# A change to a kernel

A Trainium2 kernel in Tile. Each change is traced through the code before it is run; then its result is given, and at the end why.

## The inputs

From the reference program:

~~~python
D_MODEL = 1024
BATCH = 1
SEQ = 512
DEPTH = 2
N_MEM = 256
BLOCK_Q = 128
MIX_WIDTH = D_MODEL
MEM_WIDTH = D_MODEL // 4
MAIN_WIDTH = MIX_WIDTH - MEM_WIDTH
MEM_HEADS = 4
MEM_DIM = MEM_WIDTH // MEM_HEADS
MLA_V = 64
MLA_HEADS = MAIN_WIDTH // MLA_V
MLA_NOPE = 64
MLA_ROPE = 32
MLA_QK = MLA_NOPE + MLA_ROPE
Q_LORA = 384
KV_LORA = 256
ROPE_THETA = 10000.0
MAX_POS_OFFSET = 4096
FOX_DIM = 64
FOX_HEADS = MAIN_WIDTH // FOX_DIM
EPS = 1e-6
N_A = (DEPTH + 1) // 2
N_B = DEPTH // 2
A_IN = Q_LORA + KV_LORA + MLA_ROPE + MEM_WIDTH + MIX_WIDTH
B_IN = 3 * MAIN_WIDTH + FOX_HEADS + MEM_WIDTH + MIX_WIDTH
DEPTH_2 = 1
CHUNK = 64
SSD_HEADS = 16
SSD_HEAD_DIM = 64
SSD_INNER = SSD_HEADS * SSD_HEAD_DIM
SSD_GROUPS = 2
SSD_STATE = 128
SSD_CONV = 4
SSD_SCAN_CHUNK = CHUNK
CONV_DIM = SSD_INNER + 2 * SSD_GROUPS * SSD_STATE
SB_HEADS = 16
SB_HEAD_DIM = 64
SB_INNER = SB_HEADS * SB_HEAD_DIM
SB_BLOCK = 128
N_BRANCH = 2
IN_COLS = sum(IN_SIZES)
_drawn_inputs = setup_inputs
def setup_inputs(seed=0):
    out = dict(first_inputs(seed))
    for name, value in second_inputs(seed + 1).items():
        if name != "x":
            out[name + "_2"] = value
    return out
def setup_inputs(seed=0):
    import zlib
    import numpy as np
    out = dict(_drawn_inputs(seed))
    spreads = {}
    factors = {'norm_post': 4.422,
     'mem_norm': 7.424,
     'q_norm_a': 6.038,
     'kv_norm_a': 3.917,
     'b_gate_2': 46.847,
     'conv_b_2': 17.932,
     'd_skip_2': 139.691,
     'norm_pre_2': 4.692,
     'dt_bias_2': 2.819,
     'a_log_2': 3.979,
     'ssd_norm_2': 23.935,
     'norm_post_2': 7.132}
    for name, (base, spread) in spreads.items():
        noise = np.random.default_rng([zlib.crc32(name.encode()), seed]).standard_normal(out[name].shape)
        drawn = base * np.exp(spread * noise) if base else spread * noise
        out[name] = __import__('jax').numpy.asarray(drawn.astype(out[name].dtype))
    for name, factor in factors.items():
        out[name] = (out[name] * factor).astype(out[name].dtype)
    return out
~~~

## The kernel

This version passes the check below. Parts that the changes do not touch are left out, as marked.

~~~python
from contextlib import ExitStack
import numpy as np
import concourse.bass as bass
import concourse.tile as tile
from concourse import mybir
from concourse._compat import with_exitstack
F32 = mybir.dt.float32
F32R = mybir.dt.float32r
I32 = mybir.dt.int32
AF = mybir.ActivationFunctionType
ALU = mybir.AluOpType
AX = mybir.AxisListType
S = 512
D = 1024
M = 256
KT = 8
P = 128
EPS = 1e-6
BIG = float(2.0 ** 100)
OFF = {0: 0, 1: 512, 3: 896, 2: 1024}
BANKS = ((0, 512), (512, 512), (1024, 256))
NPK = 1280
SV = {}
# ... lines 24 to 31 left out
NSV = _n
CT = {}
# ... lines 34 to 40 left out
NCT = _n
@with_exitstack
def tile_kernel(ctx: ExitStack, tc: tile.TileContext, I, out, tap=None):
    nc = tc.nc
    V, A, G, T, SY = nc.vector, nc.scalar, nc.gpsimd, nc.tensor, nc.sync
    cp = ctx.enter_context(tc.tile_pool(name="cp", bufs=1))
    wp = ctx.enter_context(tc.tile_pool(name="wp", bufs=3))
    pg = ctx.enter_context(tc.tile_pool(name="pg", bufs=55))
    wk = ctx.enter_context(tc.tile_pool(name="wk", bufs=2))
    sm = ctx.enter_context(tc.tile_pool(name="sm", bufs=4))
    ps = ctx.enter_context(tc.tile_pool(name="ps", bufs=2, space=bass.MemoryType.PSUM))
    uid = [0]
    def nm(s):
        uid[0] += 1
        return f"{s}{uid[0]}"
    def page(dt=F32):
        return pg.tile([P, S], dt, tag="page", name=nm("page"))
    def tmp(dt=F32):
        return wk.tile([P, S], dt, tag="tmp", name=nm("tmp"), bufs=6)
    def bank(tag, bufs):
        return ps.tile([P, 512], F32, tag=tag, name=nm(tag), bufs=bufs)
    def pj():
        return bank("pj", 2)
    def at():
        return bank("at", 5)
    def pvb():
        return bank("pv", 1)
    def small(n=4, dt=F32):
        return sm.tile([P, n], dt, tag=f"small{n}", name=nm("sm"), bufs=12)
    def mm(o, l, r, start, stop, skip=False):
        if skip:
            T.matmul(o, l, r, start=start, stop=stop, skip_group_check=True)
        else:
            T.matmul(o, l, r, start=start, stop=stop)
    def tt(o, a, b, op, eng=None):
        (eng or V).tensor_tensor(o, a, b, op=op)
    def stt(o, a, s, b, op0, op1):
        V.scalar_tensor_tensor(o, a, s, b, op0=op0, op1=op1)
    def hi(o, a, scale=1.0):
        A.activation(o, a, AF.Copy, scale=scale)
    def lo(o, a, h, scale=None, eng=None):
        if scale is None:
            tt(o, a, h.bitcast(F32), ALU.subtract, eng)
        else:
            stt(o, a, scale, h.bitcast(F32), ALU.mult, ALU.subtract)
    ct = cp.tile([P, NCT], F32, name="ct")
    sv = cp.tile([P, NSV], F32, name="sv")
    def svc(name, k=0):
        c = SV[name] + k
        return sv[:, c:c + 1]
    def c_(name, w):
        c = CT[name]
        return ct[:, c:c + w]
    def load_h(src):
        ts_ = [page() for _ in range(KT)]
        for k in range(KT):
            SY.dma_start(ts_[k], src[:, k * S:(k + 1) * S])
        return ts_
    hT = load_h(I["x"])
    SY.dma_start(sv, I["sv"])
    SY.dma_start(ct, I["ct"])
    pos_i = wk.tile([P, S], I32, tag="tmp", name="pos_i", bufs=6)
    SY.dma_start(pos_i, I["pos"])
    memT = [page() for _ in range(4)]
    for k in range(4):
        SY.dma_start(memT[k], I["mem"][:, k * S:(k + 1) * S])
    ident = c_("ident", P)
    cmask = c_("cmask", S)
    ones = cp.tile([P, P], F32, name="ones")
    G.memset(ones, 1.0)
    zeros = cp.tile([P, 64], F32, name="zeros")
    G.memset(zeros, 0.0)
    identR = cp.tile([P, P], F32R, name="identR")
    A.activation(identR, ident, AF.Copy)
    sbmaskR = cp.tile([P, P], F32R, name="sbmaskR")
    A.activation(sbmaskR, c_("sbmask", P), AF.Copy)
    negtriR = cp.tile([P, P], F32R, name="negtriR")
    A.activation(negtriR, c_("negtri", P), AF.Copy)
    negoneR = cp.tile([P, P], F32R, name="negoneR")
    A.activation(negoneR, ones, AF.Copy, scale=-1.0)
    VZ = []
    for i in range(3):
        pair = []
        for w in range(2):
            t = cp.tile([P, 4, 192], F32R, name=f"vz{i}_{w}")
# ... lines 126 to 129 left out
    def vz_next():
        v = VZ[vzi[0] % 3]
        vzi[0] += 1
        return v
    def vz_out(t, j0, nj):
        return t.rearrange("p j (a b) -> p j a b", b=64)[:, j0:j0 + nj, 0:3:2, :]
    wcount = [0]
    def wunit(src, n=1024):
        raw = wp.tile([P, 1024], F32, tag="wr", name=nm("wr"), bufs=3)
        h = wp.tile([P, 1024], F32R, tag="wh", name=nm("wh"), bufs=2)
        l = wp.tile([P, 1024], F32R, tag="wl", name=nm("wl"), bufs=2)
        SY.dma_start(raw[:, :n], src)
        hi(h[:, :n], raw[:, :n])
        wcount[0] += 1
        lo(l[:, :n], raw[:, :n], h[:, :n], eng=G if wcount[0] % 3 else V)
        return h, l
    def fm(po, w, X, nk=KT, base=0, stride=P, m=P, n=S):
        h, l = w
        XH, XL = X
        for k in range(nk):
            mm(po[:m, :n], h[:, base + k * stride: base + k * stride + m], XH[k][:, :n], k == 0, False)
        for k in range(nk):
            mm(po[:m, :n], l[:, base + k * stride: base + k * stride + m], XH[k][:, :n], False, False)
        for k in range(nk):
            mm(po[:m, :n], h[:, base + k * stride: base + k * stride + m], XL[k][:, :n], False, k == nk - 1)
    def proj(src, X, n=S):
        po = pj()
        fm(po, wunit(src), X, n=n)
        return po
    def rnorm(ss, n, ntok):
        nb = ntok // P
        po = pj()
        for j in range(nb):
            mm(po[:, j:j + 1], ss[:, j * P:(j + 1) * P], ones[:, 0:1], True, True)
        v = small(4)[:, :nb]
        V.tensor_scalar(v, po[:, :nb], 1.0 / n, EPS, op0=ALU.mult, op1=ALU.add)
        yi = small(4, I32)[:, :nb]
        V.tensor_scalar(yi, v.bitcast(I32), 1, None, op0=ALU.logical_shift_right)
        y = small(4, I32)[:, :nb]
        V.tensor_scalar(y, yi, -1.0, 1597463007.0, op0=ALU.mult, op1=ALU.add)
        y = y.bitcast(F32)
        for _ in range(3):
            a = small(4)[:, :nb]
            tt(a, y, y, ALU.mult)
            b = small(4)[:, :nb]
            stt(b, a, -0.5, v, ALU.mult, ALU.mult)
            y2 = small(4)[:, :nb]
            stt(y2, b, 1.5, y, ALU.add, ALU.mult)
            y = y2
        return y
    def bcast(r, ntok):
        nb = ntok // P
        d = tmp()
        d3 = d.rearrange("p (j q) -> p j q", q=P)[:, :nb]
        tt(d3, ident.unsqueeze(1).to_broadcast([P, nb, P]), r.unsqueeze(2).to_broadcast([P, nb, P]), ALU.mult)
        po = pj()
        mm(po[:, :ntok], ones, d[:, :ntok], True, True)
        return po
    def sumsq(tiles, ntok=S, src_psum=None):
        ss = None
        for t in tiles:
            q = tmp()
            A.activation(q[:, :ntok], t, AF.Square)
            if ss is None:
                ss = q
            else:
                tt(ss[:, :ntok], ss[:, :ntok], q[:, :ntok], ALU.add)
        return ss
    def normed(tiles, rb, gname, ntok=S):
        XH, XL = [], []
        for k, t in enumerate(tiles):
            f = tmp()[:, :ntok]
            stt(f, t, svc(gname, k), rb[:, :ntok], ALU.mult, ALU.mult)
            h, l = page(F32R), page(F32R)
            hi(h[:, :ntok], f)
            lo(l[:, :ntok], f, h[:, :ntok], eng=G if k % 2 else V)
            XH.append(h)
            XL.append(l)
        return XH, XL
    def q_stack(po, scale=1.0):
        t = wk.tile([P, 2, S], F32R, tag="qs", name=nm("qs"), bufs=2)
        hi(t[0:64, 0], po[0:64], scale)
        hi(t[64:128, 1], po[64:128], scale)
        stt(t[64:128, 0], po[0:64], scale, t[0:64, 0].bitcast(F32), ALU.mult, ALU.subtract)
        stt(t[0:64, 1], po[64:128], scale, t[64:128, 1].bitcast(F32), ALU.mult, ALU.subtract)
        return t
    def k_dup(po, n=S, scale=None):
        hl = wk.tile([P, 2, S], F32R, tag="hl", name=nm("hl"), bufs=1)
        t = wk.tile([P, 2, 2, S], F32R, tag="kd", name=nm("kd"), bufs=2)
        hi(hl[:, 0, :n], po[:, :n], scale or 1.0)
        lo(hl[:, 1, :n], po[:, :n], hl[:, 0, :n], scale=scale)
        for a in range(2):
            for b in range(2):
                SY.dma_start(t[64 * b:64 * b + 64, a, :, :n].bitcast(F32), hl[64 * a:64 * a + 64, :, :n].bitcast(F32))
        return t
    def v_tm(srcs, X, nj, ncol_half=4):
        ws = [wunit(s) for s in srcs]
        XH, XL = X
        slots = [vz_next(), vz_next()]
        for j0 in range(0, nj, 2):
            po = pj()
            for j in (j0, j0 + 1):
                o = po[:, (j - j0) * 256:(j - j0) * 256 + 256]
                tk = slice(j * P, (j + 1) * P)
                for ps_, (x, wi) in enumerate(((XH, 0), (XH, 1), (XL, 0))):
                    for k in range(KT):
                        w = ws[k // 4][wi][:, (k % 4) * 256:(k % 4) * 256 + 256]
                        mm(o, x[k][:, tk], w, ps_ == 0 and k == 0, ps_ == 2 and k == KT - 1)
            p4 = po.rearrange("p (j a b) -> p j a b", j=2, b=64)
            for p2 in range(2):
                zh, zl = slots[p2]
                src = p4[:, :, 2 * p2:2 * p2 + 2, :]
                hi(vz_out(zh, j0, 2), src)
                lo(vz_out(zl, j0, 2), src, vz_out(zh, j0, 2))
        return slots
    def softmax_T(scores, scale, causal):
        mx, nb, l, rl = small(4), small(4), small(4), small(4)
        if causal:
            p3, p02, p1 = page(), page(), page()
            pt = (p02[:, 0:128], p1[:, 0:256], p02[:, 128:512], p3)
        else:
            p01, p23 = page(), page()
            pt = (p01[:, :M], p01[:, M:], p23[:, :M], p23[:, M:])
        sb = None
        for i in (3, 2, 1, 0) if causal else range(4):
            n = (i + 1) * P if causal else M
            if causal:
                if i != 0:
                    sb = at()
                if i == 2:
                    s2 = sb
                sp = (s2[:, 384:512] if i == 0 else sb[:, :n])
            else:
                if i % 2 == 0:
                    sb = at()
                sp = sb[:, (i % 2) * M:(i % 2) * M + M]
            scores(i, sp, n)
            p = pt[i]
            if causal:
                V.tensor_tensor_reduce(p, sp, cmask[:, S - n:], op0=ALU.add, op1=ALU.max,
                                       accum_out=mx[:, i:i + 1], scale=1.0, scalar=-3.0e38)
                src = p
            else:
                V.tensor_reduce(mx[:, i:i + 1], sp, axis=AX.X, op=ALU.max)
                src = sp
            V.tensor_scalar(nb[:, i:i + 1], mx[:, i:i + 1], -scale, None, op0=ALU.mult)
            A.activation(p, src, AF.Exp, bias=nb[:, i:i + 1], scale=scale, accum_out=l[:, i:i + 1])
            V.reciprocal(rl[:, i:i + 1], l[:, i:i + 1])
            V.tensor_scalar(p, p, rl[:, i:i + 1], None, op0=ALU.mult)
        PH, PL = [], []
        if causal:
            groups = (((2,), 2, 256), ((1, 3), 1, 512), ((0,), 0, 512))
        else:
            groups = (((0,), 0, 512), ((1,), 1, 512))
        for js, bi, w in groups:
            tb = at()
            for j in js:
                for i in range(j if causal else 0, 4):
                    c = OFF[j] + (i - j) * P - bi * 512 if causal else i * P
                    T.transpose(tb[:, c:c + P], pt[i][:, j * P:(j + 1) * P], ident)
            h, l2 = page(F32R), page(F32R)
            hi(h[:, :w], tb[:, :w])
            lo(l2[:, :w], tb[:, :w], h[:, :w])
            PH.append(h)
            PL.append(l2)
        if causal:
            PH.reverse()
            PL.reverse()
        return PH, PL
    def pv_acc(pv, vz, a, PH, PL, causal, first, last):
        zh, zl = vz
        js = range(4) if causal else range(2)
        seq = []
        for j in js:
            if causal:
                bi, c, w, q0 = OFF[j] // 512, OFF[j] % 512, S - j * P, j * P
            else:
                bi, c, w, q0 = j, 0, S, 0
            vs = slice(64 * a, 64 * a + P)
            for z, p in ((zh, PH), (zl, PH), (zh, PL)):
                seq.append((pv[:, q0:q0 + w], z[:, j, vs], p[bi][:, c:c + w]))
        for n, (o, l, r) in enumerate(seq):
            mm(o, l, r, first and n == 0, last and n == len(seq) - 1)
    def gated(pv, sg2):
        f = tmp()
        stt(f, pv, 0.5, sg2, ALU.mult, ALU.mult)
        h, l = page(F32R), page(F32R)
        hi(h, f)
        lo(l, f, h, eng=G)
        return h, l
    def silu2(po, o=None):
        t = tmp()
        A.activation(t, po, AF.Tanh, scale=0.5)
        o = o or page()
        stt(o, t, 1.0, po, ALU.add, ALU.mult)
        return o
    pos_f = tmp()
    V.tensor_copy(pos_f, pos_i)
    rope = []
    for w in ("a", "b"):
# ... lines 330 to 332 left out
        V.tensor_scalar(kk, u, 12582912.0, None, op0=ALU.add)
        V.tensor_scalar(kk, kk, 12582912.0, None, op0=ALU.subtract)
# ... lines 335 to 341 left out
        if w == "a":
            G.memset(r[0:64], 1.0)
        else:
            G.memset(r[64:128], 1.0)
        rope.append(r)
    mem_t = [memT[k // 2][:, (k % 2) * M:(k % 2) * M + M] for k in range(KT)]
    ss = sumsq(mem_t, M)
    rb = bcast(rnorm(ss, D, M), M)
    mn = [page(F32R) for _ in range(8)]
    MX = tuple([mn[4 * w + k // 2][:, (k % 2) * M:(k % 2) * M + M] for k in range(KT)] for w in range(2))
    for k in range(KT):
        f = tmp()[:, :M]
        stt(f, mem_t[k], svc("memn", k), rb[:, :M], ALU.mult, ALU.mult)
        hi(MX[0][k], f)
        lo(MX[1][k], f, MX[0][k])
    hsave = [tc.dram_tile([P, KT * S], F32, name=f"hsave{i}") for i in range(2)]
    def residual(X, wsrc, gname, src, dst):
        os, ss = [], None
        hT = load_h(src)
        for n in range(KT):
            po = proj(wsrc[n], X)
            o = page()
            A.activation(o, po, AF.Copy)
            q = tmp()
            A.activation(q, po, AF.Square)
            if ss is None:
                ss = q
            else:
                tt(ss, ss, q, ALU.add)
            os.append(o)
        rb = bcast(rnorm(ss, D, S), S)
        for k in range(KT):
            stt(os[k], os[k], svc(gname, k), rb, ALU.mult, ALU.mult)
            tt(os[k], hT[k], os[k], ALU.add)
            SY.dma_start(dst[:, k * S:(k + 1) * S], os[k])
        return os
    def prenorm(hT, gname):
        ss = sumsq(hT)
        rb = bcast(rnorm(ss, D, S), S)
        return normed(hT, rb, gname)
    def mem_attention(layer, qsrc, X, Y, sg):
        km = []
        for p2 in range(2):
            po = proj(I["wm"][layer * 4 + p2], MX, n=M)
            km.append(k_dup(po, M))
        vm = v_tm([I["wm"][layer * 4 + 2], I["wm"][layer * 4 + 3]], MX, 2)
        for p2 in range(2):
            qs = q_stack(proj(qsrc[p2], X))
            pv = pvb()
            for a in range(2):
                def scores(i, sp, n):
                    mm(sp, qs[:, a, i * P:(i + 1) * P], km[p2][:, a, 0, :M], True, False)
                    mm(sp, qs[:, a, i * P:(i + 1) * P], km[p2][:, a, 1, :M], False, True)
                PH, PL = softmax_T(scores, 0.125, False)
                pv_acc(pv, vm[p2], a, PH, PL, False, a == 0, a == 1)
            Y[6 + p2] = gated(pv, sg[6 + p2])
    X = prenorm(hT, "pre0")
    if tap:
        for k in range(KT):
            tap(f"xa{k}", X[0][k].bitcast(F32))
    cq = []
    for n in range(3):
        o = page()
        A.activation(o, proj(I["wa"][n], X), AF.Copy)
        cq.append(o)
    ckv = []
    for n in range(2):
        o = page()
        A.activation(o, proj(I["wa"][3 + n], X), AF.Copy)
        ckv.append(o)
    po = pj()
    fm(po, wunit(I["wkr"], 512), X, stride=64, m=64)
    kr = tmp()
    tt(kr[0:64], po[0:64], rope[1][0:64], ALU.mult)
    po = pj()
    mm(po, c_("fold", P)[0:64], kr[0:64], True, True)
    krh = [page(F32R), page(F32R)]
    hi(krh[0], po)
    lo(krh[1], po, krh[0])
    def k_slots():
        kt = [wk.tile([P, 2, 2, S], F32R, tag="kd", name=f"ks{i}", bufs=2) for i in range(2)]
        return [kt[i // 2][:, i % 2] for i in range(4)]
    sg = [silu2(proj(I["wa"][7 + n], X)) for n in range(8)]
    Y = [None] * 8
    mem_attention(0, [I["wa"][5], I["wa"][6]], X, Y, sg)
    KS = k_slots()
    for i in range(4):
        r = slice(64, 128) if i % 2 == 0 else slice(0, 64)
        for w in range(2):
            SY.dma_start(KS[i][r, w].bitcast(F32), krh[w][r].bitcast(F32))
    cqn = normed(cq, bcast(rnorm(sumsq(cq), 384, S), S), "qn")
    ckvn = normed(ckv, bcast(rnorm(sumsq(ckv), 256, S), S), "kvn")
    sc_a = float(np.float32(96 ** -0.5))
    for g in range(3):
        wkv = wunit(I["wkvu"][g])
        slots = [vz_next(), vz_next()]
        for j0 in (0, 2):
            po = pj()
            for j in (j0, j0 + 1):
                o = po[:, (j - j0) * 256:(j - j0) * 256 + 256]
                tk = slice(j * P, (j + 1) * P)
# ... lines 443 to 452 left out
        for p2 in range(2):
# ... lines 454 to 463 left out
            for a in range(2):
                po = pj()
                fm(po, wq, cqn, nk=3, base=a * 384)
                f = tmp()
                tt(f, po, rope[a], ALU.mult)
                qs = wk.tile([P, 2, S], F32R, tag="qs", name=nm("qa"), bufs=2)
                hi(qs[:, 0], f)
                lo(qs[:, 1], f, qs[:, 0], eng=G)
                ks = KS[(2 * pr + a) % 4]
                def scores(i, sp, n):
                    q = slice(i * P, (i + 1) * P)
                    mm(sp, qs[:, 0, q], ks[:, 0, :n], True, False)
                    mm(sp, qs[:, 0, q], ks[:, 1, :n], False, False)
                    mm(sp, qs[:, 1, q], ks[:, 0, :n], False, True)
                PH, PL = softmax_T(scores, sc_a, True)
                pv_acc(pv, slots[p2], a, PH, PL, True, a == 0, a == 1)
            Y[pr] = gated(pv, sg[pr])
    hT = residual(([y[0] for y in Y], [y[1] for y in Y]), [I["wo"][n] for n in range(8)], "post0", I["x"], hsave[0])
    if tap:
        for k in range(KT):
            tap(f"ha{k}", hT[k])
    def softplus(z, rows):
        e, u, p_ = tmp()[:rows], tmp()[:rows], tmp()[:rows]
        V.tensor_scalar(e, z, 40.0, None, op0=ALU.min)
        A.activation(e, e, AF.Exp)
        A.activation(u, e, AF.Ln, bias=1.0)
        tt(u, u, z, ALU.max)
        V.tensor_scalar(p_, e, -1.0 / 6, None, op0=ALU.mult)
        for cst in (1.0 / 5, -1.0 / 4, 1.0 / 3, -1.0 / 2, 1.0):
            stt(p_, p_, cst, e, ALU.add, ALU.mult)
        m = wk.tile([P, S], I32, tag="tmp", name=nm("msk"), bufs=6)[:rows]
        V.tensor_scalar(m, e, 0.0625, None, op0=ALU.is_lt)
        V.copy_predicated(u, m, p_)
        return u
    X = prenorm(hT, "pre1")
    po = pj()
    fm(po, wunit(I["wf"], 96), X, stride=12, m=12)
    z = tmp()
    V.tensor_scalar(z[:12], po[:12], svc("bf")[:12], -1.0, op0=ALU.add, op1=ALU.mult)
    sp_ = softplus(z[:12], 12)
    fc = tmp()
    V.tensor_tensor_scan(fc[:12], sp_, sp_, 0.0, ALU.add, ALU.bypass)
    FR, FB = page(F32R), page()
    A.activation(FR, c_("frow", 1).to_broadcast([P, S]), AF.Copy)
    V.tensor_copy(FB, c_("fcol", 1).to_broadcast([P, S]))
    hi(FR[0:12], fc[:12])
    lo(FR[32:44], fc[:12], FR[0:12])
    A.activation(FB[64:76], FR[0:12].bitcast(F32), AF.Copy, scale=-1.0)
    A.activation(FB[96:108], FR[32:44].bitcast(F32), AF.Copy, scale=-1.0)
    sg = [silu2(proj(I["wb"][20 + n], X)) for n in range(8)]
    Y = [None] * 8
    mem_attention(1, [I["wb"][18], I["wb"][19]], X, Y, sg)
    for g in range(3):
        slots = v_tm([I["wb"][12 + 2 * g], I["wb"][13 + 2 * g]], X, 4)
        for p2 in range(2):
            pr = g * 2 + p2
            kd = k_dup(proj(I["wb"][6 + pr], X))
            qs = q_stack(proj(I["wb"][pr], X), 0.125)
            pv = pvb()
            for a in range(2):
                hd = 2 * pr + a
                fl = tmp(F32R)
                V.tensor_scalar(fl, FB, c_("fsel", 12)[:, hd:hd + 1], None, op0=ALU.mult)
                def scores(i, sp, n):
                    q = slice(i * P, (i + 1) * P)
                    mm(sp, qs[:, a, q], kd[:, a, 0, :n], True, False)
                    mm(sp, qs[:, a, q], kd[:, a, 1, :n], False, False)
                    mm(sp, fl[:, q], FR[:, :n], False, True)
                PH, PL = softmax_T(scores, 1.0, True)
                pv_acc(pv, slots[p2], a, PH, PL, True, a == 0, a == 1)
            Y[pr] = gated(pv, sg[pr])
    hT = residual(([y[0] for y in Y], [y[1] for y in Y]), [I["wo"][8 + n] for n in range(8)], "post1", hsave[0], hsave[1])
    if tap:
        for k in range(KT):
            tap(f"hb{k}", hT[k])
    X = prenorm(hT, "pre2")
    WC = I["wc"]
    po = pj()
    fm(po, wunit(I["wdt"], 128), X, stride=16, m=16)
    z = tmp()
    V.tensor_scalar(z[:16], po[:16], svc("dtb")[:16], None, op0=ALU.add)
    dt = softplus(z[:16], 16)
    na = small(1)
    A.activation(na[:16], svc("alog")[:16], AF.Exp)
    da = tmp()
    V.tensor_scalar(da[:16], dt, na[:16], -1.0, op0=ALU.mult, op1=ALU.mult)
    AR = [page() for _ in range(3)]
# ... lines 551 to 553 left out
    AHL = [page(F32R) for _ in range(3)]
    for (base, w), t in zip(BANKS, AHL):
# ... lines 556 to 558 left out
    sel = cp.tile([P, 16], F32R, name="sel")
# ... lines 560 to 564 left out
    nA = cp.tile([P, 4, 16], F32, name="nA")
    A.activation(nA, tb[:, 0:64].rearrange("p (j h) -> p j h", h=16), AF.Copy, scale=-1.0)
    dtT = cp.tile([P, 4, 16], F32, name="dtT")
    V.tensor_copy(dtT, tb[:, 64:128].rearrange("p (j h) -> p j h", h=16))
    cvh = cp.tile([P, 60], F32, name="cvh")
    V.tensor_scalar(cvh, sv[:, SV["convw"]:SV["convw"] + 60], 0.5, None, op0=ALU.mult)
    def conv(n):
        po = proj(WC[8 + n], X)
        acc = tmp()
        A.activation(acc, po, AF.Identity, bias=cvh[:, 48 + n:49 + n], scale=cvh[:, n * 4 + 3:n * 4 + 4])
        for d in (1, 2, 3):
            stt(acc[:, d:], po[:, :S - d], cvh[:, n * 4 + 3 - d:n * 4 + 4 - d], acc[:, d:], ALU.mult, ALU.add)
        t = tmp()
        A.activation(t, acc, AF.Tanh)
        o = page()
        stt(o, t, 1.0, acc, ALU.add, ALU.mult)
        return o
    BC = []
# ... lines 583 to 586 left out
        lo(l, o, h, eng=G)
        BC.append((h, l))
    GM = []
    for g in range(2):
        (bh, bl), (chh, cl) = BC[g], BC[2 + g]
        gm = [page() for _ in range(3)]
        for js, base, w in (((0,), 0, 512), ((1, 3), 512, 512), ((2,), 1024, 256)):
            tb = at()
            for j in js:
# ... lines 596 to 600 left out
                mm(o, bl[:, q], chh[:, j * P:], False, True)
            A.activation(gm[base // 512][:, :w], tb[:, :w], AF.Copy)
        for j in range(4):
            b = gm[OFF[j] // 512][:, OFF[j] % 512:OFF[j] % 512 + P]
            G.affine_select(b, b, pattern=[[1, P]], compare_op=ALU.is_ge, fill=0.0, base=0, channel_multiplier=-1)
        GM.append(gm)
    xs = [conv(n) for n in range(8)]
    sz = [silu2(proj(WC[n], X)) for n in range(8)]
    if tap:
        tap("dt", dt)
        tap("dtT", dtT)
        tap("nA", nA)
        for k in range(KT):
            tap(f"xs{k}", xs[k])
    gy = []
    for g in range(4):
        slots = [vz_next(), vz_next()]
        for j0 in (0, 2):
# ... lines 619 to 632 left out
        for p2 in range(2):
            pr = 2 * g + p2
            pv = pvb()
            for a in range(2):
                hd = 2 * pr + a
                PH, PL = [], []
                for js, bi, w in (((0,), 0, 512), ((1, 3), 1, 512), ((2,), 2, 256)):
# ... lines 640 to 647 left out
                    tt(e, e, GM[hd // 8][bi][:, :w], ALU.mult, G if bi else V)
                    h, l = page(F32R), page(F32R)
                    hi(h[:, :w], e)
                    lo(l[:, :w], e, h[:, :w], eng=V if bi else G)
                    PH.append(h)
                    PL.append(l)
                pv_acc(pv, slots[p2], a, PH, PL, True, a == 0, a == 1)
            y = tmp()
            stt(y, xs[pr], svc("dskip", pr), pv, ALU.mult, ALU.add)
            stt(sz[pr], y, 0.5, sz[pr], ALU.mult, ALU.mult)
    if tap:
        for k in range(KT):
            tap(f"gy{k}", sz[k])
    YH, YL = [], []
    for g in range(2):
        ts_ = sz[4 * g:4 * g + 4]
        rb = bcast(rnorm(sumsq(ts_), 512, S), S)
        for k in range(4):
            f = tmp()
            stt(f, ts_[k], svc("ssdn", 4 * g + k), rb, ALU.mult, ALU.mult)
            h, l = page(F32R), page(F32R)
            hi(h, f)
            lo(l, f, h, eng=G)
            YH.append(h)
            YL.append(l)
    bgh = cp.tile([P, 16], F32, name="bgh")
    V.tensor_scalar(bgh, sv[:, SV["bgate"]:SV["bgate"] + 16], 0.5, None, op0=ALU.mult)
    m1 = []
    for n in range(8):
        t = tmp()
        A.activation(t, proj(WC[52 + n], X), AF.Tanh, bias=bgh[:, n:n + 1], scale=0.5)
        po = proj(I["wp"][n], (YH, YL))
        o = page()
        stt(o, t, 1.0, po, ALU.add, ALU.mult)
        m1.append(o)
    ob = []
    A.preload_act_table_set("natural_log_exp_and_others")
    for g in range(4):
        slots = v_tm([WC[36 + 2 * g], WC[37 + 2 * g]], X, 4)
        for p2 in range(2):
            pr = 2 * g + p2
            qd = k_dup(proj(WC[20 + pr], X), scale=0.125)
            kst = q_stack(proj(WC[28 + pr], X))
            pv = pvb()
            for a in range(2):
                zb, SH, SL = [], [], []
                for js, base, w in (((0,), 0, 512), ((1, 3), 512, 512), ((2,), 1024, 256)):
                    b = at()
                    zb.append(b)
# ... lines 697 to 714 left out
                PH, PL = [None] * 3, [None] * 3
# ... lines 716 to 733 left out
            o = page()
            A.activation(o, pv, AF.Copy)
            ob.append(o)
    if tap:
        for k in range(KT):
            tap(f"ob{k}", ob[k])
    Y = []
    for n in range(8):
        s2 = silu2(proj(WC[44 + n], X), tmp())
        Y.append(gated(ob[n], s2))
    YY = ([y[0] for y in Y], [y[1] for y in Y])
    ZH, ZL = [], []
    for n in range(8):
        t = tmp()
        A.activation(t, proj(WC[60 + n], X), AF.Tanh, bias=bgh[:, 8 + n:9 + n], scale=0.5)
        po = proj(I["wp"][8 + n], YY)
        m2 = tmp()
        stt(m2, t, 1.0, po, ALU.add, ALU.mult)
        tt(m2, m2, m1[n], ALU.add)
        h, l = page(F32R), page(F32R)
        hi(h, m2, 0.5)
        lo(l, m2, h, scale=0.5)
        ZH.append(h)
        ZL.append(l)
    residual((ZH, ZL), [I["wp"][16 + n] for n in range(8)], "post2", hsave[1], out)
def _units(w, cols=P):
    k, n = w.shape
    return np.ascontiguousarray(
        w.reshape(k // P, P, n // cols, cols).transpose(2, 1, 0, 3).reshape(n // cols, P, -1)
    )
def _vunits(w):
    n = w.shape[1]
    return np.ascontiguousarray(
        w.reshape(2, 4, P, n // 256, 256).transpose(3, 0, 2, 1, 4).reshape(2 * (n // 256), P, 1024)
    )
def _cols(v):
    return v.reshape(-1, P).T
def _constants():
# ... lines 772 to 793 left out
    return c
def prepare(x, mem, positions, norm_pre, norm_post, mem_norm, w_mem_kv, w_out, w_in_a, q_norm_a,
            kv_norm_a, w_q_up_a, w_kv_up_a, w_in_b, b_f, norm_pre_2, w_in_2, b_gate_2, conv_w_2,
            conv_b_2, dt_bias_2, a_log_2, d_skip_2, ssd_norm_2, w_ssd_proj_2, w_sb_proj_2, w_out_2,
# ... lines 798 to 802 left out
    sv = np.zeros((P, NSV), np.float32)
    def put(name, v):
        sv[:v.shape[0], SV[name]:SV[name] + v.shape[1]] = v
# ... lines 806 to 824 left out
    wa = w_in_a[0]
    a["wa"] = _units(np.concatenate([wa[:, :640], wa[:, 672:]], 1))
    kr = wa[:, 640:672]
# ... lines 828 to 842 left out
    wb = w_in_b[0]
# ... lines 844 to 852 left out
def kernel(**inputs):
# ... lines 854 to 857 left out
    ins = {
        n: nc.dram_tensor(f"in_{n}_dram", a.shape, mybir.dt.from_np(a.dtype), kind="ExternalInput").ap()
        for n, a in arrays.items()
    }
    out = nc.dram_tensor("out_0_dram", (P, KT * S), F32, kind="ExternalOutput").ap()
# ... lines 863 to 868 left out
~~~

## The check

Each version is built for the chip and then run in the instruction-level simulator with its race detector on. The run must end, and the outputs must be finite and agree with the reference within bounds. A version can fail by a data race, a semaphore race, a deadlock, NaN or inf, wrong values, a read of memory that it has not written, or a refusal by the build. The simulator fills memory that was never written with NaN and refuses most reads of bytes that still belong to an earlier tile. Tile gives a tile its slot at its first write; tiles of one tag take their slots in the order in which the code first writes them, while other ready work may be reordered; a deadlock over slots is found when the kernel is built. The race detector takes semaphore waits and drains, with what follows from them, as order. Queue order serves between TensorE's matmuls and transposes, except in the row-tile case below; on another engine it does not order a compute instruction's write after an earlier compute instruction's read, whatever the distance. It also counts as data races, when nothing orders them, two engines on one PSUM bank and 32-partition quadrant, reads included; two matmuls from different row tiles of one tiling mode into one bank and quadrant; and two Pool instructions in which different Q7 cores both read or both write the same 16 partitions, the cores being counted from each operand's start partition. A wait on an engine's compute instruction covers its earlier compute instructions. Most reads of SBUF or PSUM bytes last written under another tensor's name are refused, padding included.

## Change 1, to the kernel above

~~~diff
--- before.py
+++ after.py
@@ -43,6 +43,7 @@
 def tile_kernel(ctx: ExitStack, tc: tile.TileContext, I, out, tap=None):
     nc = tc.nc
     V, A, G, T, SY = nc.vector, nc.scalar, nc.gpsimd, nc.tensor, nc.sync
+    ctx.enter_context(tc.manual_schedule(engines={mybir.EngineType.SP}))
     cp = ctx.enter_context(tc.tile_pool(name="cp", bufs=1))
     wp = ctx.enter_context(tc.tile_pool(name="wp", bufs=3))
     pg = ctx.enter_context(tc.tile_pool(name="pg", bufs=55))
@@ -96,14 +97,11 @@
         for k in range(KT):
             SY.dma_start(ts_[k], src[:, k * S:(k + 1) * S])
         return ts_
+    SY.dma_start(sv, I["sv"])
     hT = load_h(I["x"])
-    SY.dma_start(sv, I["sv"])
     SY.dma_start(ct, I["ct"])
     pos_i = wk.tile([P, S], I32, tag="tmp", name="pos_i", bufs=6)
     SY.dma_start(pos_i, I["pos"])
-    memT = [page() for _ in range(4)]
-    for k in range(4):
-        SY.dma_start(memT[k], I["mem"][:, k * S:(k + 1) * S])
     ident = c_("ident", P)
     cmask = c_("cmask", S)
     ones = cp.tile([P, P], F32, name="ones")
@@ -147,11 +145,10 @@
         h, l = w
         XH, XL = X
         for k in range(nk):
-            mm(po[:m, :n], h[:, base + k * stride: base + k * stride + m], XH[k][:, :n], k == 0, False)
-        for k in range(nk):
-            mm(po[:m, :n], l[:, base + k * stride: base + k * stride + m], XH[k][:, :n], False, False)
-        for k in range(nk):
-            mm(po[:m, :n], h[:, base + k * stride: base + k * stride + m], XL[k][:, :n], False, k == nk - 1)
+            c = base + k * stride
+            mm(po[:m, :n], h[:, c:c + m], XH[k][:, :n], k == 0, False)
+            mm(po[:m, :n], l[:, c:c + m], XH[k][:, :n], False, False)
+            mm(po[:m, :n], h[:, c:c + m], XL[k][:, :n], False, k == nk - 1)
     def proj(src, X, n=S):
         po = pj()
         fm(po, wunit(src), X, n=n)
@@ -185,7 +182,7 @@
         po = pj()
         mm(po[:, :ntok], ones, d[:, :ntok], True, True)
         return po
-    def sumsq(tiles, ntok=S, src_psum=None):
+    def sumsq(tiles, ntok=S, eng=None):
         ss = None
         for t in tiles:
             q = tmp()
@@ -193,8 +190,30 @@
             if ss is None:
                 ss = q
             else:
-                tt(ss[:, :ntok], ss[:, :ntok], q[:, :ntok], ALU.add)
+                tt(ss[:, :ntok], ss[:, :ntok], q[:, :ntok], ALU.add, eng)
         return ss
+    def gained(tiles, gname):
+        XH, XL = [], []
+        for k, t in enumerate(tiles):
+            h, l = page(F32R), page(F32R)
+            hi(h, t, svc(gname, k))
+            lo(l, t, h, scale=svc(gname, k))
+            XH.append(h)
+            XL.append(l)
+        return XH, XL
+    def prenorm(hT, gname):
+        X = gained(hT, gname)
+        r = rnorm(sumsq(hT, eng=G), D, S)
+        rb = page()
+        A.activation(rb, bcast(r, S), AF.Copy)
+        return X, rb, r
+    def scaled(po, rb, n=S, c=None):
+        o = tmp()[:, :n]
+        if c is None:
+            tt(o, po[:, :n], rb[:, :n], ALU.mult)
+        else:
+            stt(o, po[:, :n], c, rb[:, :n], ALU.mult, ALU.mult)
+        return o
     def normed(tiles, rb, gname, ntok=S):
         XH, XL = [], []
         for k, t in enumerate(tiles):
@@ -206,23 +225,23 @@
             XH.append(h)
             XL.append(l)
         return XH, XL
-    def q_stack(po, scale=1.0):
+    def q_stack(x):
         t = wk.tile([P, 2, S], F32R, tag="qs", name=nm("qs"), bufs=2)
-        hi(t[0:64, 0], po[0:64], scale)
-        hi(t[64:128, 1], po[64:128], scale)
-        stt(t[64:128, 0], po[0:64], scale, t[0:64, 0].bitcast(F32), ALU.mult, ALU.subtract)
-        stt(t[0:64, 1], po[64:128], scale, t[64:128, 1].bitcast(F32), ALU.mult, ALU.subtract)
+        hi(t[0:64, 0], x[0:64])
+        hi(t[64:128, 1], x[64:128])
+        lo(t[64:128, 0], x[0:64], t[0:64, 0])
+        lo(t[0:64, 1], x[64:128], t[64:128, 1])
         return t
-    def k_dup(po, n=S, scale=None):
+    def k_dup(x, n=S):
         hl = wk.tile([P, 2, S], F32R, tag="hl", name=nm("hl"), bufs=1)
         t = wk.tile([P, 2, 2, S], F32R, tag="kd", name=nm("kd"), bufs=2)
-        hi(hl[:, 0, :n], po[:, :n], scale or 1.0)
-        lo(hl[:, 1, :n], po[:, :n], hl[:, 0, :n], scale=scale)
+        hi(hl[:, 0, :n], x[:, :n])
+        lo(hl[:, 1, :n], x[:, :n], hl[:, 0, :n], eng=G)
         for a in range(2):
             for b in range(2):
-                SY.dma_start(t[64 * b:64 * b + 64, a, :, :n].bitcast(F32), hl[64 * a:64 * a + 64, :, :n].bitcast(F32))
+                A.dma_start(t[64 * b:64 * b + 64, a, :, :n].bitcast(F32), hl[64 * a:64 * a + 64, :, :n].bitcast(F32))
         return t
-    def v_tm(srcs, X, nj, ncol_half=4):
+    def v_tm(srcs, X, nj, r):
         ws = [wunit(s) for s in srcs]
         XH, XL = X
         slots = [vz_next(), vz_next()]
@@ -238,9 +257,10 @@
             p4 = po.rearrange("p (j a b) -> p j a b", j=2, b=64)
             for p2 in range(2):
                 zh, zl = slots[p2]
-                src = p4[:, :, 2 * p2:2 * p2 + 2, :]
-                hi(vz_out(zh, j0, 2), src)
-                lo(vz_out(zl, j0, 2), src, vz_out(zh, j0, 2))
+                for j in (j0, j0 + 1):
+                    src = p4[:, j - j0, 2 * p2:2 * p2 + 2, :]
+                    hi(vz_out(zh, j, 1)[:, 0], src, r[:, j:j + 1])
+                    lo(vz_out(zl, j, 1)[:, 0], src, vz_out(zh, j, 1)[:, 0], scale=r[:, j:j + 1])
         return slots
     def softmax_T(scores, scale, causal):
         mx, nb, l, rl = small(4), small(4), small(4), small(4)
@@ -310,19 +330,18 @@
                 seq.append((pv[:, q0:q0 + w], z[:, j, vs], p[bi][:, c:c + w]))
         for n, (o, l, r) in enumerate(seq):
             mm(o, l, r, first and n == 0, last and n == len(seq) - 1)
-    def gated(pv, sg2):
-        f = tmp()
-        stt(f, pv, 0.5, sg2, ALU.mult, ALU.mult)
+    def gated(o, x):
+        silu2(x)
+        stt(x, o, 0.5, x, ALU.mult, ALU.mult)
         h, l = page(F32R), page(F32R)
-        hi(h, f)
-        lo(l, f, h, eng=G)
+        hi(h, x)
+        lo(l, x, h, eng=G)
         return h, l
-    def silu2(po, o=None):
+    def silu2(x):
         t = tmp()
-        A.activation(t, po, AF.Tanh, scale=0.5)
-        o = o or page()
-        stt(o, t, 1.0, po, ALU.add, ALU.mult)
-        return o
+        A.activation(t, x, AF.Tanh, scale=0.5)
+        stt(x, t, 1.0, x, ALU.add, ALU.mult)
+        return x
     pos_f = tmp()
     V.tensor_copy(pos_f, pos_i)
     rope = []
@@ -344,16 +363,26 @@
         else:
             G.memset(r[64:128], 1.0)
         rope.append(r)
-    mem_t = [memT[k // 2][:, (k % 2) * M:(k % 2) * M + M] for k in range(KT)]
-    ss = sumsq(mem_t, M)
-    rb = bcast(rnorm(ss, D, M), M)
-    mn = [page(F32R) for _ in range(8)]
-    MX = tuple([mn[4 * w + k // 2][:, (k % 2) * M:(k % 2) * M + M] for k in range(KT)] for w in range(2))
-    for k in range(KT):
-        f = tmp()[:, :M]
-        stt(f, mem_t[k], svc("memn", k), rb[:, :M], ALU.mult, ALU.mult)
-        hi(MX[0][k], f)
-        lo(MX[1][k], f, MX[0][k])
+    mem_ = {}
+    def memory(tiles):
+        mt = [tiles[k // 2][:, (k % 2) * M:(k % 2) * M + M] for k in range(KT)]
+        mh, ml = [page(F32R) for _ in range(4)], [page(F32R) for _ in range(4)]
+        MX = tuple([m[k // 2][:, (k % 2) * M:(k % 2) * M + M] for k in range(KT)] for m in (mh, ml))
+        for k in range(KT):
+            hi(MX[0][k], mt[k], svc("memn", k))
+            lo(MX[1][k], mt[k], MX[0][k], scale=svc("memn", k))
+        if not mem_:
+            r = cp.tile([P, 4], F32, name="rmem")
+            V.tensor_copy(r[:, 0:2], rnorm(sumsq(mt, M, eng=G), D, M))
+            rb = cp.tile([P, M], F32, name="rbmem")
+            A.activation(rb, bcast(r[:, 0:2], M)[:, :M], AF.Copy)
+            mem_["r"], mem_["rb"] = r, rb
+        return MX
+    def load_mem():
+        ts_ = [page() for _ in range(4)]
+        for k in range(4):
+            SY.dma_start(ts_[k], I["mem"][:, k * S:(k + 1) * S])
+        return ts_
     hsave = [tc.dram_tile([P, KT * S], F32, name=f"hsave{i}") for i in range(2)]
     def residual(X, wsrc, gname, src, dst):
         os, ss = [], None
@@ -372,21 +401,24 @@
         rb = bcast(rnorm(ss, D, S), S)
         for k in range(KT):
             stt(os[k], os[k], svc(gname, k), rb, ALU.mult, ALU.mult)
-            tt(os[k], hT[k], os[k], ALU.add)
+            tt(os[k], hT[k], os[k], ALU.add, G if k % 2 else V)
             SY.dma_start(dst[:, k * S:(k + 1) * S], os[k])
         return os
-    def prenorm(hT, gname):
-        ss = sumsq(hT)
-        rb = bcast(rnorm(ss, D, S), S)
-        return normed(hT, rb, gname)
-    def mem_attention(layer, qsrc, X, Y, sg):
+    def mem_kv(layer, MX):
         km = []
         for p2 in range(2):
             po = proj(I["wm"][layer * 4 + p2], MX, n=M)
-            km.append(k_dup(po, M))
-        vm = v_tm([I["wm"][layer * 4 + 2], I["wm"][layer * 4 + 3]], MX, 2)
+            km.append(k_dup(scaled(po, mem_["rb"], M), M))
+        vm = v_tm([I["wm"][layer * 4 + 2], I["wm"][layer * 4 + 3]], MX, 2, mem_["r"])
+        return km, vm
+    def raw(pv):
+        o = page()
+        A.activation(o, pv, AF.Copy)
+        return o
+    def mem_attention(km, vm, qsrc, X, rb):
+        O = []
         for p2 in range(2):
-            qs = q_stack(proj(qsrc[p2], X))
+            qs = q_stack(scaled(proj(qsrc[p2], X), rb))
             pv = pvb()
             for a in range(2):
                 def scores(i, sp, n):
@@ -394,43 +426,45 @@
                     mm(sp, qs[:, a, i * P:(i + 1) * P], km[p2][:, a, 1, :M], False, True)
                 PH, PL = softmax_T(scores, 0.125, False)
                 pv_acc(pv, vm[p2], a, PH, PL, False, a == 0, a == 1)
-            Y[6 + p2] = gated(pv, sg[6 + p2])
-    X = prenorm(hT, "pre0")
-    if tap:
-        for k in range(KT):
-            tap(f"xa{k}", X[0][k].bitcast(F32))
+            O.append(raw(pv))
+        return O
+    def gate(O, srcs, X, rb):
+        YH, YL = [], []
+        for n in range(8):
+            h, l = gated(O[n], scaled(proj(srcs[n], X), rb))
+            YH.append(h)
+            YL.append(l)
+        return YH, YL
+    X, rb, r = prenorm(hT, "pre0")
     cq = []
     for n in range(3):
         o = page()
-        A.activation(o, proj(I["wa"][n], X), AF.Copy)
+        tt(o, proj(I["wa"][n], X), rb, ALU.mult)
         cq.append(o)
     ckv = []
     for n in range(2):
         o = page()
-        A.activation(o, proj(I["wa"][3 + n], X), AF.Copy)
+        tt(o, proj(I["wa"][3 + n], X), rb, ALU.mult)
         ckv.append(o)
     po = pj()
     fm(po, wunit(I["wkr"], 512), X, stride=64, m=64)
     kr = tmp()
     tt(kr[0:64], po[0:64], rope[1][0:64], ALU.mult)
+    tt(kr[0:64], kr[0:64], rb[0:64], ALU.mult)
     po = pj()
     mm(po, c_("fold", P)[0:64], kr[0:64], True, True)
     krh = [page(F32R), page(F32R)]
     hi(krh[0], po)
     lo(krh[1], po, krh[0])
-    def k_slots():
-        kt = [wk.tile([P, 2, 2, S], F32R, tag="kd", name=f"ks{i}", bufs=2) for i in range(2)]
-        return [kt[i // 2][:, i % 2] for i in range(4)]
-    sg = [silu2(proj(I["wa"][7 + n], X)) for n in range(8)]
-    Y = [None] * 8
-    mem_attention(0, [I["wa"][5], I["wa"][6]], X, Y, sg)
-    KS = k_slots()
+    kt = [wk.tile([P, 2, 2, S], F32R, tag="kd", name=f"ks{i}", bufs=2) for i in range(2)]
+    KS = [kt[i // 2][:, i % 2] for i in range(4)]
     for i in range(4):
-        r = slice(64, 128) if i % 2 == 0 else slice(0, 64)
+        rr = slice(64, 128) if i % 2 == 0 else slice(0, 64)
         for w in range(2):
-            SY.dma_start(KS[i][r, w].bitcast(F32), krh[w][r].bitcast(F32))
+            SY.dma_start(KS[i][rr, w].bitcast(F32), krh[w][rr].bitcast(F32))
     cqn = normed(cq, bcast(rnorm(sumsq(cq), 384, S), S), "qn")
     ckvn = normed(ckv, bcast(rnorm(sumsq(ckv), 256, S), S), "kvn")
+    O = []
     sc_a = float(np.float32(96 ** -0.5))
     for g in range(3):
         wkv = wunit(I["wkvu"][g])
@@ -468,7 +502,7 @@
                 tt(f, po, rope[a], ALU.mult)
                 qs = wk.tile([P, 2, S], F32R, tag="qs", name=nm("qa"), bufs=2)
                 hi(qs[:, 0], f)
-                lo(qs[:, 1], f, qs[:, 0], eng=G)
+                lo(qs[:, 1], f, qs[:, 0])
                 ks = KS[(2 * pr + a) % 4]
                 def scores(i, sp, n):
                     q = slice(i * P, (i + 1) * P)
@@ -477,8 +511,12 @@
                     mm(sp, qs[:, 1, q], ks[:, 0, :n], False, True)
                 PH, PL = softmax_T(scores, sc_a, True)
                 pv_acc(pv, slots[p2], a, PH, PL, True, a == 0, a == 1)
-            Y[pr] = gated(pv, sg[pr])
-    hT = residual(([y[0] for y in Y], [y[1] for y in Y]), [I["wo"][n] for n in range(8)], "post0", I["x"], hsave[0])
+            O.append(raw(pv))
+    km, vm = mem_kv(0, memory(load_mem()))
+    O += mem_attention(km, vm, I["wa"][5:7], X, rb)
+    Y = gate(O, I["wa"][7:15], X, rb)
+    km, vm = mem_kv(1, memory(load_mem()))
+    hT = residual(Y, [I["wo"][n] for n in range(8)], "post0", I["x"], hsave[0])
     if tap:
         for k in range(KT):
             tap(f"ha{k}", hT[k])
@@ -495,11 +533,12 @@
         V.tensor_scalar(m, e, 0.0625, None, op0=ALU.is_lt)
         V.copy_predicated(u, m, p_)
         return u
-    X = prenorm(hT, "pre1")
+    X, rb, r = prenorm(hT, "pre1")
     po = pj()
     fm(po, wunit(I["wf"], 96), X, stride=12, m=12)
     z = tmp()
-    V.tensor_scalar(z[:12], po[:12], svc("bf")[:12], -1.0, op0=ALU.add, op1=ALU.mult)
+    tt(z[:12], po[:12], rb[:12], ALU.mult)
+    V.tensor_scalar(z[:12], z[:12], svc("bf")[:12], -1.0, op0=ALU.add, op1=ALU.mult)
     sp_ = softplus(z[:12], 12)
     fc = tmp()
     V.tensor_tensor_scan(fc[:12], sp_, sp_, 0.0, ALU.add, ALU.bypass)
@@ -510,15 +549,14 @@
     lo(FR[32:44], fc[:12], FR[0:12])
     A.activation(FB[64:76], FR[0:12].bitcast(F32), AF.Copy, scale=-1.0)
     A.activation(FB[96:108], FR[32:44].bitcast(F32), AF.Copy, scale=-1.0)
-    sg = [silu2(proj(I["wb"][20 + n], X)) for n in range(8)]
-    Y = [None] * 8
-    mem_attention(1, [I["wb"][18], I["wb"][19]], X, Y, sg)
+    OM = mem_attention(km, vm, I["wb"][18:20], X, rb)
+    O = []
     for g in range(3):
-        slots = v_tm([I["wb"][12 + 2 * g], I["wb"][13 + 2 * g]], X, 4)
+        slots = v_tm([I["wb"][12 + 2 * g], I["wb"][13 + 2 * g]], X, 4, r)
         for p2 in range(2):
             pr = g * 2 + p2
-            kd = k_dup(proj(I["wb"][6 + pr], X))
-            qs = q_stack(proj(I["wb"][pr], X), 0.125)
+            kd = k_dup(scaled(proj(I["wb"][6 + pr], X), rb))
+            qs = q_stack(scaled(proj(I["wb"][pr], X), rb, c=0.125))
             pv = pvb()
             for a in range(2):
                 hd = 2 * pr + a
@@ -531,17 +569,20 @@
                     mm(sp, fl[:, q], FR[:, :n], False, True)
                 PH, PL = softmax_T(scores, 1.0, True)
                 pv_acc(pv, slots[p2], a, PH, PL, True, a == 0, a == 1)
-            Y[pr] = gated(pv, sg[pr])
-    hT = residual(([y[0] for y in Y], [y[1] for y in Y]), [I["wo"][8 + n] for n in range(8)], "post1", hsave[0], hsave[1])
+            O.append(raw(pv))
+    O += OM
+    Y = gate(O, I["wb"][20:28], X, rb)
+    hT = residual(Y, [I["wo"][8 + n] for n in range(8)], "post1", hsave[0], hsave[1])
     if tap:
         for k in range(KT):
             tap(f"hb{k}", hT[k])
-    X = prenorm(hT, "pre2")
+    X, rb, r = prenorm(hT, "pre2")
     WC = I["wc"]
     po = pj()
     fm(po, wunit(I["wdt"], 128), X, stride=16, m=16)
     z = tmp()
-    V.tensor_scalar(z[:16], po[:16], svc("dtb")[:16], None, op0=ALU.add)
+    tt(z[:16], po[:16], rb[:16], ALU.mult)
+    V.tensor_scalar(z[:16], z[:16], svc("dtb")[:16], None, op0=ALU.add)
     dt = softplus(z[:16], 16)
     na = small(1)
     A.activation(na[:16], svc("alog")[:16], AF.Exp)
@@ -569,7 +610,7 @@
     cvh = cp.tile([P, 60], F32, name="cvh")
     V.tensor_scalar(cvh, sv[:, SV["convw"]:SV["convw"] + 60], 0.5, None, op0=ALU.mult)
     def conv(n):
-        po = proj(WC[8 + n], X)
+        po = scaled(proj(WC[8 + n], X), rb)
         acc = tmp()
         A.activation(acc, po, AF.Identity, bias=cvh[:, 48 + n:49 + n], scale=cvh[:, n * 4 + 3:n * 4 + 4])
         for d in (1, 2, 3):
@@ -605,7 +646,6 @@
             G.affine_select(b, b, pattern=[[1, P]], compare_op=ALU.is_ge, fill=0.0, base=0, channel_multiplier=-1)
         GM.append(gm)
     xs = [conv(n) for n in range(8)]
-    sz = [silu2(proj(WC[n], X)) for n in range(8)]
     if tap:
         tap("dt", dt)
         tap("dtT", dtT)
@@ -652,19 +692,21 @@
                     PH.append(h)
                     PL.append(l)
                 pv_acc(pv, slots[p2], a, PH, PL, True, a == 0, a == 1)
-            y = tmp()
-            stt(y, xs[pr], svc("dskip", pr), pv, ALU.mult, ALU.add)
-            stt(sz[pr], y, 0.5, sz[pr], ALU.mult, ALU.mult)
+            stt(xs[pr], xs[pr], svc("dskip", pr), pv, ALU.mult, ALU.add)
+    for n in range(8):
+        s2 = silu2(scaled(proj(WC[n], X), rb))
+        stt(xs[n], xs[n], 0.5, s2, ALU.mult, ALU.mult)
+    sz = xs
     if tap:
         for k in range(KT):
             tap(f"gy{k}", sz[k])
     YH, YL = [], []
     for g in range(2):
         ts_ = sz[4 * g:4 * g + 4]
-        rb = bcast(rnorm(sumsq(ts_), 512, S), S)
+        rbg = bcast(rnorm(sumsq(ts_), 512, S), S)
         for k in range(4):
             f = tmp()
-            stt(f, ts_[k], svc("ssdn", 4 * g + k), rb, ALU.mult, ALU.mult)
+            stt(f, ts_[k], svc("ssdn", 4 * g + k), rbg, ALU.mult, ALU.mult)
             h, l = page(F32R), page(F32R)
             hi(h, f)
             lo(l, f, h, eng=G)
@@ -672,22 +714,14 @@
             YL.append(l)
     bgh = cp.tile([P, 16], F32, name="bgh")
     V.tensor_scalar(bgh, sv[:, SV["bgate"]:SV["bgate"] + 16], 0.5, None, op0=ALU.mult)
-    m1 = []
-    for n in range(8):
-        t = tmp()
-        A.activation(t, proj(WC[52 + n], X), AF.Tanh, bias=bgh[:, n:n + 1], scale=0.5)
-        po = proj(I["wp"][n], (YH, YL))
-        o = page()
-        stt(o, t, 1.0, po, ALU.add, ALU.mult)
-        m1.append(o)
     ob = []
     A.preload_act_table_set("natural_log_exp_and_others")
     for g in range(4):
-        slots = v_tm([WC[36 + 2 * g], WC[37 + 2 * g]], X, 4)
+        slots = v_tm([WC[36 + 2 * g], WC[37 + 2 * g]], X, 4, r)
         for p2 in range(2):
             pr = 2 * g + p2
-            qd = k_dup(proj(WC[20 + pr], X), scale=0.125)
-            kst = q_stack(proj(WC[28 + pr], X))
+            qd = k_dup(scaled(proj(WC[20 + pr], X), rb, c=0.125))
+            kst = q_stack(scaled(proj(WC[28 + pr], X), rb))
             pv = pvb()
             for a in range(2):
                 zb, SH, SL = [], [], []
@@ -737,19 +771,23 @@
     if tap:
         for k in range(KT):
             tap(f"ob{k}", ob[k])
-    Y = []
+    m1 = []
     for n in range(8):
-        s2 = silu2(proj(WC[44 + n], X), tmp())
-        Y.append(gated(ob[n], s2))
-    YY = ([y[0] for y in Y], [y[1] for y in Y])
+        t = scaled(proj(WC[52 + n], X), rb)
+        A.activation(t, t, AF.Tanh, bias=bgh[:, n:n + 1], scale=0.5)
+        po = proj(I["wp"][n], (YH, YL))
+        o = page()
+        stt(o, t, 1.0, po, ALU.add, ALU.mult)
+        m1.append(o)
+    YY = gate(ob, WC[44:52], X, rb)
     ZH, ZL = [], []
     for n in range(8):
-        t = tmp()
-        A.activation(t, proj(WC[60 + n], X), AF.Tanh, bias=bgh[:, 8 + n:9 + n], scale=0.5)
+        t = scaled(proj(WC[60 + n], X), rb)
+        A.activation(t, t, AF.Tanh, bias=bgh[:, 8 + n:9 + n], scale=0.5)
         po = proj(I["wp"][8 + n], YY)
-        m2 = tmp()
-        stt(m2, t, 1.0, po, ALU.add, ALU.mult)
-        tt(m2, m2, m1[n], ALU.add)
+        stt(t, t, 1.0, po, ALU.add, ALU.mult)
+        tt(m1[n], t, m1[n], ALU.add)
+        m2 = m1[n]
         h, l = page(F32R), page(F32R)
         hi(h, m2, 0.5)
         lo(l, m2, h, scale=0.5)
~~~

### Trace

**Step 1. The hunks.**
- `manual_schedule` pins SP's queue to code order. The `sv` load moves before `x`, and the early `memT` loads (4 pages) go.
- `fm` interleaves the three products per k in the same bank.
- `sumsq` gains `eng`. New are `gained`, `prenorm` (returns X, page `rb`, small `r`) and `scaled` (a tmp).
- `q_stack` and `k_dup` now read SBUF. `k_dup` uses Pool for the low part and ACT's queue for its DMAs.
- `v_tm` scales per token by `r[:, j:j+1]`.
- `gated` and `silu2` work in place.
- `memory` is called twice. New cp tiles are `rmem` and `rbmem`.
- `residual` puts odd adds on Pool. `mem_kv`, `raw`, `mem_attention` and `gate` are reordered.
- Layers A and B gate at the end. In the third layer `sz` becomes `xs`, and `m1` moves after stick-breaking.

**Step 2. Algebra.** Does deferring the norm keep the values? `gained` gives h·gain. The factor is per token, so it commutes with a projection over features. Feature-major outputs multiply by `rb`, whose column is the token. Token-major output (`v_tm`) has tokens on partitions: `rnorm` puts token j·128+p at `r[p, j]`, and `tk = slice(j * P, (j + 1) * P)` uses that same j. For `wf`, z is (po·rb + bf)·(−1); for `wdt`, po·rb + dtb. `kr` gets rope, then rb, before the fold, which mixes features only. The cq and ckv tiles are scaled before their own norms, so EPS acts as before. The conv shifts tokens, so the scaling must precede it: `po = scaled(proj(WC[8 + n], X), rb)` does. Gates scale before tanh and bias. The 0.125 moves into `scaled(..., c=0.125)`. Values agree.

**Step 3. Shapes in `v_tm`.** `vz_out(zh, j, 1)` is [P,1,2,64], and `[:, 0]` gives [P,2,64]. `p4` is [P,2,4,64], so `src` is [P,2,64]. For j0=2, j=3 the source index is 1 and the destination is 3. For memory, nj=2 uses r columns 0 and 1, both written by `V.tensor_copy(r[:, 0:2], ...)`. Columns 2 and 3 of `rmem` stay unread.

**Step 4. Operand legality.** `hi` now takes a [P,1] scale. The Trainium skill allows an ACTIVATE's scale to be an immediate or a per-partition pointer. Copy (id 128) has its own operand handling in the back end, which the skill does not detail, so a small doubt stays. `lo` with a pointer scale uses V's `scalar_tensor_tensor`, and its PSUM form has one PSUM tensor.

Does Pool touch PSUM? `k_dup` receives only `scaled` results at printed calls, `sumsq(..., eng=G)` adds tmps, and `residual` adds pages. It does not.

Do V's two SBUF inputs start in different quadrants? In `q_stack`, `lo(t[64:128, 0], x[0:64], t[0:64, 0])` has both inputs at 0, and the other has both at 64. The kr and z operands start at 0. Every added Pool instruction covers partitions 0–127 from start 0, so cores match.

**Step 5. Long-lived `r`.** `small4` has 12 slots, and `r` now lives through every `v_tm` of layers B and C while each softmax takes four more. Would that wedge? Slots come from a free pool: the page tag already mixes X, held for a layer, with softmax pages. One held slot leaves 11, and `rnorm` needs about 5. The memory's factors have cp tiles of their own.

**Step 6. Page slots (55).**
- Layer A, loop: X 16, rb 1, rope at least 2, cqn 6, ckvn 4, O 5, softmax 9 is 43.
- Gate: X 16, rb 1, O 8, Y up to 16 is 41. Second memory: Y 16, mem 4, MX 8. Residual: Y 16, hT 8, os 8.
- Layer B: X 16, rb 1, FR and FB 2, OM 2, O 5, softmax 9 is 35.
- SSD: sz is gone, so it is lighter than before by 8, less rb.
- Stick-breaking: X 16, rb 1, YH/YL 16, ob 7 is 40 on the last pair (previously X 16, m1 8, ob 7 = 31). That leaves 15. SH/SL and PH/PL, if pages, take 12. Lines 697–733 are unseen, so three pages of slack is what can be stated.
- m1: 41 + 8 = 49. Final loop at trip n: X 16 + rb 1 + YY 16 + Z 2(n+1) + m1 (8−n) = 43+n, so 50 at n=7.

No printed total exceeds 55.

**Step 7. tmp (6), kd (2), hl, VZ.** Conv holds po, acc and t; softplus holds z, e, u, p_ and m, five. `gate` holds x and t. These fit.

kd: KS takes both slots until the layer-A loop ends, and no `k_dup` comes before that. `mem_kv(0)` then takes both, and `mem_attention` releases them before `mem_kv(1)`, which holds both across the residual and `prenorm`, where nothing uses kd. Layer B reads km in `mem_attention` before its first `k_dup`. The three VZ pairs: vm of layer 1 occupies two, and no `vz_next` lies between `mem_kv(1)` and its use.

**Step 8. SP in code order.** Can SP's head wait on something behind it? Each load needs slots freed by readers earlier in the code, whose data come from earlier loads. `residual` stores depend on weights loaded before them. `load_h` of `hsave[0]` follows its stores in code order, and Tile tracks that dependency. Sequential execution fits by steps 6 and 7, so no cycle shows. `k_dup` DMAs on ACT wait for `hi` and Pool's `lo`, and Tile emits those waits; hl's next write waits for the reading DMAs.

**Step 9. In-place and moved reads.** `stt(xs[pr], xs[pr], ..., pv, ...)` overwrites xs during the group loop. Lines 619–632 read xs, unseen; group g covers pairs 2g and 2g+1, so reading only its own pair would be safe. `m1` reads YH/YL, still live. `bgh` is written before its readers. KS's rope halves are written once, before the loop. `sv` is loaded before `gained` reads it. Names such as `silu2`'s second argument have no remaining printed caller.

**Step 10. PSUM.** `fm` keeps start at k=0's first product and stop at the last, one bank. Inside `scaled`, `proj`'s bank has one reader, V. `conv` now frees its bank sooner. Bank sharing between V and ACT in `v_tm` is ordered by Tile's same-bank tracking.

**Step 11. Space in bytes.** Pages 112640, tmp 12288, qs 8192, hl 4096, kd 16384, wr/wh/wl 28672, VZ 18432 make 200704. sv is 156 columns, 624. ct is about 4240 (partly unseen). Other cp is about 3700, smalls about 770. That is about 210040, plus 1024 and 32, so about 211100 against about 212800. It fits on printed figures; unseen tiles could matter.

**Step 12. Weighing.** No certain fault was found. The riskiest new access is `r` feeding `v_tm` late; it is closed by the free slot pool and by `rnorm`'s column j matching `tk`. Residual risks are a slot deadlock in stick-breaking, space, and the pointer scale on Copy. The forecast is a pass.

Verdict before the run: it passes the check (chance of passing: 77 in 100).

### Result

The version passed the check.

## Why change 1 passed

A near version deadlocked:

~~~text
DeadlockException: Deadlock detected!
Tile kd834_3699 (needed by I-3702, InstDMACopy from kernel.py::241) is waiting for a slot of tag 'kd' of pool 'wk' (bufs=2); all of that tag's slots are held by kd682_2912, kd689_2953.
Tile hl888_3942 (needed by I-3944, InstActivation from kernel.py::80) is waiting for a slot of tag 'hl' of pool 'wk' (bufs=1); all of that tag's slots are held by hl833_3698.
Tile pj946_4279 (needed by I-4286, InstMatmult from kernel.py::74) is waiting for a slot of tag 'pj' of pool 'ps' (bufs=2); all of that tag's slots are held by pj944_4165, pj945_4222.
[cut]
~~~

From that version to this one (the hunks that bear on the fault; 7 others are left out):

~~~diff
--- before.py
+++ after.py
@@ -550,4 +550,5 @@
     A.activation(FB[64:76], FR[0:12].bitcast(F32), AF.Copy, scale=-1.0)
     A.activation(FB[96:108], FR[32:44].bitcast(F32), AF.Copy, scale=-1.0)
+    OM = mem_attention(km, vm, I["wb"][18:20], X, rb)
     O = []
     for g in range(3):
@@ -570,5 +571,5 @@
                 pv_acc(pv, slots[p2], a, PH, PL, True, a == 0, a == 1)
             O.append(raw(pv))
-    O += mem_attention(km, vm, I["wb"][18:20], X, rb)
+    O += OM
     Y = gate(O, I["wb"][20:28], X, rb)
     hT = residual(Y, [I["wo"][8 + n] for n in range(8)], "post1", hsave[0], hsave[1])
~~~

The place that decides is the `kd` tag with `bufs=2`. `km, vm = mem_kv(1, memory(load_mem()))` stands before the layer-A residual and makes two `k_dup` tiles, filling both slots until the last read of `km`. Each `p2` trip of the layer-B loop makes another `kd` tile. `OM = mem_attention(km, vm, I["wb"][18:20], X, rb)` before that loop gives `km` its last read, so the slots come free; `O += OM` afterwards keeps the gate order.

The near version called `mem_attention` after the loop. Its message fits: `kd834_3699`, needed by an InstDMACopy, waits while `kd682_2912` and `kd689_2953` hold all slots. The names show which tiles these are. `nm` numbers each name, and `kd682` and `kd689` are 7 names apart, as the two `k_dup` calls of `mem_kv` are (`pj`, `wr`, `wh`, `wl`, `tmp`, `hl`, `kd`), so they are the two `km` tiles. Counting on through the printed code, the first `k_dup` of the layer-B loop comes 145 names later, at `hl833` and `kd834`. Their readers come later in the code and need `pj` banks, whose tiles are first written in code order, behind the stalled loop. The waits on `hl` and `pj` are then likely consequences: `hl833_3698` cannot be freed until its DMAs into the stalled tile run.

The deciding rule is Tile's slot rule, applied to the order in the code; the message shows it. The earlier kernel finished each `mem_attention` before its loop. The moved call also reads `vm` before the loop's `v_tm` reuses the three `VZ` pairs; the late order's effect on those values is not run.

The trace in hindsight. The forecast was right. Step 7 decided it: "Layer B reads km in `mem_attention` before its first `k_dup`", with both `kd` slots traced from KS through `mem_kv(0)` to `mem_kv(1)`; it also covered the `VZ` pairs. The page totals (43, 35, 40, 49, 50) and the byte sum of about 211100 against about 212800 recount as written. No step that the verdict rests on is false. Step 1 is loose: `prenorm` is rewritten rather than new, and `mem_kv`, `raw` and `gate` are new rather than reordered. Step 6 rested on left-out stick-breaking lines, step 9 on left-out lines 619–632, and step 11 on unseen parts of `sv` and `ct`. The pass settles three doubts for the build and simulator: the stick-breaking page slack, the space, and the pointer scale on `AF.Copy`. The chip is not run.

To carry over. When a change computes tiles early and holds them across later work, count that tag's slots and check that their last reader comes, in code order, before the first write of the next tile of that tag beyond `bufs`.
